# A change to a kernel

A Trainium2 kernel in Tile. Each change is traced through the code before it is run; then its result is given, and at the end why.

## The inputs

From the reference program:

~~~python
D_MODEL = 1024
BATCH = 1
SEQ = 256
DEPTH = 4
N_MIXERS = 3
N_GDN = (DEPTH + 2) // 3
N_SB = (DEPTH + 1) // 3
N_DSA = DEPTH // 3
D_FF = 2816
NORM_EPS = 1e-6
ROPE_THETA = 500000.0
Q_BLOCK = 128
GDN_HEADS = 8
GDN_HEAD_DIM = 128
GDN_DIM = GDN_HEADS * GDN_HEAD_DIM
GDN_CONV = 4
GDN_CHUNK = 64
GDN_IN = 4 * GDN_DIM + 2 * GDN_HEADS
SB_HEADS = 8
SB_HEAD_DIM = 128
SB_DIM = SB_HEADS * SB_HEAD_DIM
DSA_HEADS = 8
DSA_Q_RANK = 384
DSA_KV_RANK = 256
DSA_ROPE_DIM = 32
DSA_NOPE_DIM = 96
DSA_QK_DIM = DSA_ROPE_DIM + DSA_NOPE_DIM
DSA_V_DIM = 128
DSA_IDX_HEADS = 8
DSA_IDX_DIM = 64
DSA_TOPK_MAX = 256
DSA_IN = DSA_Q_RANK + DSA_KV_RANK + DSA_ROPE_DIM + DSA_IDX_DIM + DSA_IDX_HEADS
DEPTH_2 = 2
GRID_W = 64
CTX_LEN = 256
N_SUB = 3
NA_HEADS = 8
NA_HEAD_DIM = 64
NA_KH = 8
NA_KW = 16
ML_HEADS = 4
ML_HEAD_DIM = 128
ML_CHUNK = 128
ROPE_THETA_2 = 10000.0
SG_CHUNK = 128
SG_WIDTH = 2048
SG_GROUPS = 8
NA_WIDTH = NA_HEADS * NA_HEAD_DIM
ML_WIDTH = ML_HEADS * ML_HEAD_DIM
def setup_inputs(seed=0):
    out = dict(first_inputs(seed))
    for name, value in second_inputs(seed + 1).items():
        if name != "x":
            out[name + "_2"] = value
    return out
def setup_inputs(seed=0):
    import zlib
    import numpy as np
    out = dict(_drawn_inputs(seed))
    spreads = {}
    factors = {'dsa_cq_norm': 3.309,
     'dsa_ckv_norm': 8.0,
     'dsa_kidx_norm': 3.391,
     'na_rpb_2': 47.613,
     'ml_head_g_2': 8.0,
     'sg_ln_g_2': 8.0,
     'sg_ln_b_2': 40.959,
     'sg_b_s_2': 3.888}
    for name, (base, spread) in spreads.items():
        noise = np.random.default_rng([zlib.crc32(name.encode()), seed]).standard_normal(out[name].shape)
        drawn = base * np.exp(spread * noise) if base else spread * noise
        out[name] = jnp.asarray(drawn.astype(out[name].dtype))
    for name, factor in factors.items():
        out[name] = (out[name] * factor).astype(out[name].dtype)
    return out
~~~

## The kernel

This version passes the check below. Parts that the changes do not touch are left out, as marked.

~~~python
import math
from contextlib import ExitStack, contextmanager
import numpy as np
import concourse.bacc as bacc
import concourse.bass as bass
import concourse.tile as tile
from concourse import bass_utils, mybir
F32 = mybir.dt.float32
F32R = mybir.dt.float32r
AF = mybir.ActivationFunctionType
ALU = mybir.AluOpType
AX = mybir.AxisListType
PSUM = bass.MemoryType.PSUM
D = 1024
# ... lines 15 to 20 stand in the diff
    for cols in groups:
        width = sum(w for _, w in cols)
        nk = min(2 * (1024 // width), rows // 128)
        out.append([(k0, min(nk, rows // 128 - k0), cols)
                    for k0 in range(0, rows // 128, nk)])
    return out
def weave(main, other, every):
    n = 0
    for _ in main:
        n += 1
        if n % every == 0:
            next(other, None)
    for _ in other:
        pass
# ... lines 35 to 39 left out
def window_bias(rpb):
    rows, width, kw = 4, 64, 16
    cols = np.arange(width)
    first = np.clip(cols - kw // 2, 0, width - kw)
    out = np.full((8, rows, width, rows, width), NEG, rpb.dtype)
    for i in range(rows):
        for a in range(rows):
            for q in range(width):
# ... lines 48 to 50 left out
class Weights:
    def __init__(self, net, name, array, groups):
        rows = array.shape[0]
# ... lines 54 to 58 left out
        for g in self.groups:
            self.first.append(i)
            for k0, nk, cols in g:
                width = sum(w for _, w in cols)
                at = 0
                view = packed[i, :, :nk * width].reshape(128, nk, width)
                for c0, w in cols:
                    view[:, :, at:at + w] = array[k0 * 128:(k0 + nk) * 128, c0:c0 + w].reshape(
                        nk, 128, w).transpose(1, 0, 2)
                    at += w
                i += 1
        self.ap = net.input(name, packed)
class Net:
    def __init__(self, nc, inputs):
# ... lines 73 to 82 stand in the diff
        return self.nc.dram_tensor(name, array.shape, mybir.dt.from_np(array.dtype),
                                   kind="ExternalInput").ap()
    def start(self, tc, ctx):
        self.tc = tc
        nc = self.nc
        pool = lambda name, bufs, **k: ctx.enter_context(tc.tile_pool(name=name, bufs=bufs, **k))
        self.cp = pool("consts", 1)
        self.rawp = pool("raw", 3)
        self.hip = pool("whi", 4)
        self.lop = pool("wlo", 4)
        self.p4 = pool("slot4", 17)
        self.p2 = pool("slot2", 10)
        self.p1 = pool("slot1", 15)
        self.sp = pool("small", 30)
        self.gp = pool("gates", 2)
# ... lines 98 to 104 stand in the diff
        blk = np.arange(32)
        tables = {
            "ident": part == free,
            "ones": np.ones((128, 128)),
            "le": part <= free,
            "lt": part < free,
            "gt": part > free,
            "ge": part >= free,
            "ident32": part % 32 == blk[None, :],
        }
        tables["after"] = (part < free) * NEG
        tables["before"] = (part > free) * NEG
        for b in (1, 2, 4, 8, 16):
            r, c = part % 32 // b, blk[None, :] // b
            tables[f"level{b}"] = (c % 2 == 1) & (r == c - 1)
        width = sum(v.shape[1] for v in tables.values())
        src = self.input("c_tables", np.concatenate([v.astype(np.float32) for v in tables.values()], 1))
        self.tables = self.cp.tile([128, width], F32, name="tables")
        nc.sync.dma_start(self.tables, src)
        at = 0
        for k, v in tables.items():
            setattr(self, k, self.tables[:, at:at + v.shape[1]])
            at += v.shape[1]
        self.mhalf = self.cp.tile([128, 1], F32, name="mhalf")
        nc.vector.memset(self.mhalf, -0.5)
    def t4(self, shape, name="a", dtype=F32):
        return self.p4.tile(shape, dtype, name=self.uid(name), tag="s4")
    def t2(self, shape, name="b", dtype=F32):
        return self.p2.tile(shape, dtype, name=self.uid(name), tag="s2")
    def t1(self, shape, name="c", dtype=F32):
        return self.p1.tile(shape, dtype, name=self.uid(name), tag="s1")
    def ts(self, n, name="s"):
        return self.sp.tile([128, n], F32, name=self.uid(name), tag="sm")
    def bank(self, shape=(128, 512), name="p"):
        return self.ps.tile(list(shape), F32, name=self.uid(name), tag="ps")
    def uid(self, s):
        self.n += 1
        return f"{s}_{self.n}"
    def wload(self, w, g, u0=0, u1=None):
        nc = self.nc
        out = []
        for j, (k0, nk, cols) in list(enumerate(w.groups[g]))[u0:u1]:
            width = sum(c for _, c in cols)
            n = nk * width
            raw = self.rawp.tile([128, 2048], F32, name=self.uid("raw"), tag="raw")
            nc.sync.dma_start(raw[:, :n], w.ap[w.first[g] + j][:, :n])
            step = -(-nk // 2)
            for a in range(0, nk, step):
                kn = min(step, nk - a)
                hi = self.hip.tile([128, kn, width], F32R, name=self.uid("wh"), tag="wh")
                lo = self.lop.tile([128, kn, width], F32R, name=self.uid("wl"), tag="wl")
                part = raw[:, a * width:(a + kn) * width].rearrange("p (k c) -> p k c", k=kn)
                nc.scalar.activation(hi, part, AF.Copy)
                nc.vector.tensor_sub(lo, part, hi)
                out.append((k0 + a, kn, hi, lo))
        return out
    def mm3(self, out, xh, xl, wh, wl, start, stop):
        t = self.nc.tensor
        t.matmul(out, xh, wh, start=start, stop=False)
        t.matmul(out, xh, wl, start=False, stop=False)
        t.matmul(out, xl, wh, start=False, stop=stop)
    def mmk(self, outs, xts, units, c0, c1, first=True, last=True, by_tile=False):
        if by_tile:
            for out, xt in zip(outs, xts):
                self.mmk([out], [xt], units, c0, c1, first, last)
            return
        for j, (k0, nk, hi, lo) in enumerate(units):
            for k in range(nk):
                for out, (xh, xl) in zip(outs, xts):
                    self.mm3(out, xh[:, k0 + k], xl[:, k0 + k], hi[:, k, c0:c1], lo[:, k, c0:c1],
                             first and j == 0 and k == 0,
                             last and j == len(units) - 1 and k == nk - 1)
    def rstd(self, x, n, eps=EPS):
        nc = self.nc
        ss, r = self.ts(1), self.ts(1)
        junk = self.t4([128, x.shape[-1]], "junk")
# ... lines 181 to 187 left out
    def split(self, hi, lo, src):
        self.nc.scalar.activation(hi, src, AF.Copy)
        self.nc.vector.tensor_sub(lo, src, hi)
    def transposed(self, x, nk, gain=None, shift=None, name="xt", into=None):
        nc = self.nc
        hi, lo = into or self.parts(nk, name)
        for k0 in range(0, nk, 4):
            kn = min(4, nk - k0)
            pt = self.bank((128, 4, 128), "pt")
            for k in range(kn):
                nc.tensor.transpose(pt[:, k], x[:, (k0 + k) * 128:(k0 + k + 1) * 128], self.ident)
            if gain is None:
                self.split(hi[:, k0:k0 + kn], lo[:, k0:k0 + kn], pt[:, :kn])
                continue
            if shift is not None:
                full = self.t2([128, 4, 128], "xg")
            for k in range(kn):
                g = gain[:, k0 + k:k0 + k + 1]
                if shift is None:
                    nc.scalar.activation(hi[:, k0 + k], pt[:, k], AF.Copy, scale=g)
                    nc.vector.scalar_tensor_tensor(lo[:, k0 + k], pt[:, k], g, hi[:, k0 + k],
                                                   op0=ALU.mult, op1=ALU.subtract)
                else:
                    b = shift[:, k0 + k:k0 + k + 1]
                    nc.scalar.activation(hi[:, k0 + k], pt[:, k], AF.Identity, scale=g, bias=b)
                    nc.vector.tensor_scalar(full[:, k], pt[:, k], g, b, op0=ALU.mult, op1=ALU.add)
                    nc.vector.tensor_sub(lo[:, k0 + k], full[:, k], hi[:, k0 + k])
        return hi, lo
    def ffn(self, x, xts, rs, wgu, wdn, residual):
        nc = self.nc
        nch = 6
# ... lines 219 to 227 stand in the diff
            else:
                ug = uu = self.wload(wgu, 10)
                width, g0, u0 = 256, 0, 256
            sgs = []
            pgs = [self.bank() for _ in range(NT)]
            self.mmk(pgs, xts, ug, 0, 512, by_tile=c == 0)
            for t in range(NT):
                sg = self.t2([128, width], "sg")
                nc.scalar.activation(sg, pgs[t][:, :width], AF.Silu, scale=1.0 if rs is None else rs[t])
                sgs.append(sg)
            pus = [p[:, width:] for p in pgs]
            if c < 5:
                pus = [self.bank() for _ in range(NT)]
                self.mmk(pus, xts, uu, 0, 512)
            for t in range(NT):
                pu, sg = pus[t], sgs[t]
                h = self.t2([128, width], "h")
                if rs is None:
# ... lines 246 to 248 left out
                hts[c, t] = self.transposed(h, width // 128, name="ht")
        def down(c, n, units, tiles=range(NT)):
            for j, (_, kn, hi, lo) in enumerate(units):
                for k in range(kn):
                    for t in tiles:
                        hh, hl = hts[c, t]
                        kt = kn * j + k
                        s = slice(512 * n, 512 * n + 512) if c == 5 else slice(0, 512)
                        self.mm3(acc[t][n], hh[:, kt], hl[:, kt], hi[:, k, s], lo[:, k, s],
                                 c == 0 and kt == 0, c == 5 and kt == 1)
        chunk(0)
        for c in range(1, nch):
            chunk(c)
            for n in range(2 if c < 5 else 1):
                down(c - 1, n, self.wload(wdn, 2 * (c - 1) + n))
        u4, u5 = self.wload(wdn, 9), self.wload(wdn, 10)
        out = []
        for t in range(NT):
# ... lines 267 to 269 left out
            out.append(residual(x[t], acc[t], t))
        return out
    def accs(self):
        return [[self.acc.tile([128, 512], F32, name=self.uid("acc"), tag="acc") for _ in range(2)]
                for _ in range(NT)]
    def half(self, x, acc, t):
        xn = self.t4([128, D], "x")
        for n in range(2):
            s = slice(n * 512, n * 512 + 512)
            self.nc.vector.scalar_tensor_tensor(xn[:, s], acc[n], 0.5, x[:, s],
                                                op0=ALU.mult, op1=ALU.add)
        return xn
    def ffn_weights(self, name, gu, down):
        groups = []
        for c in range(5):
            groups += [[(512 * c, 512)], [(FF + 512 * c, 512)]]
        groups.append([(2560, 256), (FF + 2560, 256)])
        wgu = Weights(self, name + "_gu", gu, groups)
        wdn = DownWeights(self, name + "_dn", down)
        return wgu, wdn
    def cols(self, name, rows):
        a = np.concatenate([r.reshape(-1, 128) for r in rows], 0).T
        ap = self.input(name, a)
        t = self.cp.tile([128, a.shape[1]], F32, name=name)
        self.nc.sync.dma_start(t, ap)
        return t
    def rms_ffn(self, x, gain, wgu, wdn):
        xts = [self.transposed(x[t], 8, gain) for t in range(NT)]
        rs = [self.rstd(x[t], D) for t in range(NT)]
        return self.ffn(x, xts, rs, wgu, wdn, self.half)
    def load_x(self, name, a):
        ap = self.input(name, a)
        out = []
        for t in range(NT):
            xt = self.t4([128, D], "x")
            self.nc.sync.dma_start(xt, ap[t * 128:(t + 1) * 128])
            out.append(xt)
        return out
    def normed(self, x, gain):
        xts = [self.transposed(x[t], 8, gain) for t in range(NT)]
        rs = [self.rstd(x[t], D) for t in range(NT)]
        self.fresh = True
        return rs, xts
    def project(self, w, g, xts, use, tiles=range(NT)):
        units = self.wload(w, g)
        width = sum(c for _, c in w.groups[g][0][2])
        ps = [self.acc.tile([128, width], F32, name=self.uid("pj"), tag="acc") for _ in tiles]
        self.mmk(ps, [xts[t] for t in tiles], units, 0, width, by_tile=self.fresh)
        self.fresh = False
        for t, p in zip(tiles, ps):
            use(t, p)
    def project_out(self, w, xts, x, residual):
        acc = self.accs()
        for n in range(2):
            last = len(w.groups[n])
            for u in range(0, last, 2):
                units = [(k0 % 8, *more) for k0, *more in self.wload(w, n, u, u + 2)]
                parts = [xt[u // 2] if isinstance(xt, list) else xt for xt in xts]
                self.mmk([a[n] for a in acc], parts, units, 0, 512, u == 0, u + 2 == last,
                         by_tile=n == 1 and u + 2 == last)
        return [residual(x[t], acc[t], t) for t in range(NT)]
    def full(self, x, acc, t):
        xn = self.t4([128, D], "x")
        for n in range(2):
            s = slice(n * 512, n * 512 + 512)
            self.nc.vector.tensor_add(xn[:, s], acc[n], x[:, s])
        return xn
    def halves(self, name, array):
        return Weights(self, name, array, [[(c, 512)] for c in range(0, array.shape[1], 512)])
    @contextmanager
    def table_of_log_and_exp(self, after):
        if self.log_exp is None and after is not None:
            with self.tc.issue_after(after.ins):
                self.log_exp = self.nc.scalar.preload_act_table_set("natural_log_exp_and_others")
        with self.tc.issue_after(self.log_exp.ins):
            yield
    def stick_breaking(self, x, gain, w_in, w_out):
        nc = self.nc
        rs, xts = self.normed(x, gain)
        qt, kt, v = [None] * 2, [None] * 2, [None] * NT
        for t in range(NT):
            v[t] = self.t4([128, 8, 128], "v")
        def heads(g, scale):
            dst = self.t4([128, 4, 256], "qk")
            def use(t, p):
                nat = self.t2([128, 512], "nat")
                nc.scalar.activation(nat, p, AF.Copy, scale=rs[t])
# ... lines 357 to 362 left out
        ots = [self.parts(8, "ot") for _ in range(NT)]
# ... lines 364 to 368 left out
        def breaks(g, h):
            z = self.bank((128, 384), "z")
            nc.tensor.matmul(z[:, :256], kt[g][:, h, :128], qt[g][:, h, :], start=True, stop=True)
            nc.tensor.matmul(z[:, 256:], kt[g][:, h, 128:], qt[g][:, h, 128:], start=True, stop=True)
# ... lines 373 to 391 left out
        def attend(g, h):
# ... lines 393 to 396 left out
            for t in range(NT):
                hi, lo = ots[t]
                self.split(hi[:, hs], lo[:, hs], o[:, t * 128:(t + 1) * 128])
        def values(g):
            def use(t, p):
                nc.scalar.activation(v[t][:, 4 * g:4 * g + 4].rearrange("p a b -> p (a b)"), p,
                                     AF.Copy, scale=rs[t])
            self.project(w_in, 4 + g, xts, use)
# ... lines 405 to 410 stand in the diff
            for h in range(4):
                attend(g, h)
        return self.project_out(w_out, ots, x, self.full)
    def gdn(self, x, gain, j):
        nc, inp = self.nc, self.inputs
        H = 8
        w_in = Weights(self, f"gdn_in{j}", inp["gdn_w_in"][j],
                       [[(c, 512)] for c in range(0, 4096, 512)] + [[(4096, 16)]])
        w_out = self.halves(f"gdn_out{j}", inp["gdn_w_out"][j])
        conv = self.small_input(f"gdn_conv{j}",
                                inp["gdn_conv"][j].reshape(4, 24, 128).transpose(2, 1, 0))
        rows = self.small_input(f"gdn_rows{j}", np.broadcast_to(np.concatenate(
            [inp["gdn_a_log"][j], inp["gdn_dt_bias"][j], inp["gdn_norm"][j]]), (128, 144)))
        a_log, dt_bias, norm = rows[:, :8], rows[:, 8:16], rows[:, 16:]
        rs, xts = self.normed(x, gain)
# ... lines 426 to 454 left out
        for t in range(NT):
            ht = slice(t * 8, t * 8 + 8)
            gm = self.t4([128, H, 128], "gm")
            nc.vector.tensor_mul(gm, self.le[:, None, :].to_broadcast([128, H, 128]), wide(g[:, ht]))
# ... lines 459 to 465 left out
            dec.append(d)
            dec_b.append(db)
        kq = [[self.t4([128, 4, 2, 128], "kq") for _ in range(2)] for _ in range(NT)]
        def conv_group(g6, table, g2=None, which=0):
            nat = [self.t2([128, 512], "nat") for _ in range(NT)]
            def use(t, p):
                nc.scalar.activation(nat[t], p, AF.Copy, scale=rs[t])
            self.project(w_in, g6, xts, use)
            ys = []
            for pr in range(2):
# ... lines 476 to 481 left out
                for c in range(2):
                    taps = conv[:, 4 * g6 + 2 * pr + c, :]
                    nc.scalar.activation(y[:, c], pt[:, c], AF.Copy, scale=taps[:, 3:4])
# ... lines 485 to 487 left out
                with self.tc.issue_after(table.ins):
                    if g2 is None:
                        nc.scalar.activation(y, y, AF.Silu)
                    else:
                        for t in range(NT):
                            nc.scalar.activation(kq[t][g2][:, 2 * pr:2 * pr + 2, which, :],
                                                 y[:, :, t * 128:(t + 1) * 128], AF.Silu)
                ys.append(y)
# ... lines 496 to 519 left out
        def products(g2):
            g4 = slice(4 * g2, 4 * g2 + 4)
# ... lines 522 to 529 left out
            for pr in range(2):
                for t in range(NT):
# ... lines 532 to 535 left out
                    hs = slice(4 * g2 + 2 * pr, 4 * g2 + 2 * pr + 2)
                    nc.vector.tensor_mul(lt_[t][:, hs], pk[:, :, 0], lt_[t][:, hs])
                    nc.vector.tensor_mul(qm[t][:, hs], pk[:, :, 1], qm[t][:, hs])
            nc.vector.tensor_mul(ed[:, g4], ed[:, g4], nk[:, 0])
            pt = self.bank((128, 4, 128), "pt")
            for c in range(4):
                nc.tensor.transpose(pt[:, c], kq[0][g2][:, c, 0, :], self.ident)
            nc.vector.tensor_mul(kd[:, g4], pt, ed[:, g4, None].to_broadcast([128, 4, 128]))
        for g2 in range(2):
            conv_group(2 + g2, e_last, g2, 0)
# ... lines 546 to 551 stand in the diff
        def rest():
            for g2 in range(2):
                ys = conv_group(4 + g2, e_last)
                yield
                for t in range(NT):
                    pt = self.bank((128, 4, 128), "pt")
                    for c in range(4):
                        nc.tensor.transpose(pt[:, c], ys[c // 2][:, c % 2, t * 128:(t + 1) * 128], self.ident)
                    nc.vector.tensor_mul(vn[t][:, 4 * g2:4 * g2 + 4], pt, inv_nk[
                        :, 8 * t + 4 * g2:8 * t + 4 * g2 + 4, None].to_broadcast([128, 4, 128]))
                yield
            for g2 in range(2):
                def use(t, p):
                    zt = zs[t][:, 4 * g2:4 * g2 + 4]
                    with self.tc.issue_after(e_last.ins):
                        nc.scalar.activation(flat(zt), p, AF.Silu, scale=rs[t])
                    nc.vector.tensor_mul(zt, zt, norm[:, None, :].to_broadcast([128, 4, 128]))
# ... lines 569 to 574 stand in the diff
        os_ = vn
# ... lines 576 to 581 stand in the diff
                    ks = self.bank((128, 4, 128), "ks")
                    for h in range(4 * n, 4 * n + 4):
                        nc.tensor.matmul(ks[:, h % 4], key(h, t, 0), state[:, h], start=True, stop=True)
                    rhs = self.t2([128, 4, 128], "r")
                    nc.vector.tensor_mul(rhs, ks, wide4(ec[:, hs]))
                    nc.vector.tensor_sub(rhs, vn[t][:, hs], rhs)
                pu = self.bank((128, 4, 128), "pu")
# ... lines 589 to 604 left out
                if t == 0:
                    nc.scalar.activation(os_[t][:, hs], po, AF.Copy)
# ... lines 607 to 609 left out
        for t in range(NT):
# ... lines 611 to 615 left out
            yts.append(self.transposed(flat(o), 8, name="yt"))
        return self.project_out(w_out, yts, x, self.full)
    def head_rstd(self, o, nh, eps=EPS):
        nc = self.nc
        d = o.shape[-1]
# ... lines 621 to 627 left out
    def inverses(self, lts):
        nc = self.nc
        H = 8
        quads = [slice(32 * c, 32 * c + 32) for c in range(4)]
# ... lines 632 to 642 left out
        for lt in lts:
# ... lines 644 to 646 left out
            diag.append(ld)
            us.append(None)
        for level in (1, 2, 4, 8, 16):
            mask = getattr(self, f"level{level}")
            for t, ld in enumerate(diag):
# ... lines 652 to 655 left out
                else:
                    px, py = self.bank((128, H, 32), "px"), self.bank((128, H, 32), "py")
                    tiles(px, pt, flipped(us[t]))
                    xs = small("xs")
                    nc.scalar.activation(xs, px, AF.Copy)
                    tiles(py, xs, us[t])
                    nc.vector.tensor_sub(new, us[t], py)
                us[t] = new
                yield
        for lt, u32 in zip(lts, us):
            t32 = flipped(u32)
            px, py = self.bank((128, H, 32), "px"), self.bank((128, H, 64), "py")
            xs = small("xs")
# ... lines 669 to 675 left out
            for a, b in pairs:
                nc.scalar.activation(xs[b], px[b], AF.Copy)
            for h in range(H):
                for a, b in pairs:
                    nc.tensor.matmul(py[b, h, :32], u32[b, h], xs[b, h], start=True, stop=True)
                    nc.tensor.matmul(py[a, h, 32:], xs[b, h], u32[b, h], start=True, stop=True)
            for c, q in enumerate(quads):
                at = slice(32 * (c % 2), 32 * (c % 2) + 32)
# ... lines 684 to 689 left out
            yield
            lo, hi = slice(0, 64), slice(64, 128)
            px, py = self.bank((128, H, 64), "px"), self.bank((128, H, 64), "py")
            xs = self.t2([128, H, 64], "xs")
            u = lt
            for h in range(H):
                nc.tensor.matmul(px[hi, h], lt[lo, h, hi], t64[lo, h], start=True, stop=True)
            nc.scalar.activation(xs[hi], px[hi], AF.Copy)
            for h in range(H):
                nc.tensor.matmul(py[lo, h], xs[hi, h], u64[hi, h], start=True, stop=True)
            nc.gpsimd.memset(u[hi, :, lo], 0.0)
            nc.vector.tensor_copy(u[lo, :, lo], u64[lo])
            nc.vector.tensor_copy(u[hi, :, hi], u64[hi])
            nc.vector.tensor_scalar(u[lo, :, hi], py[lo], -1.0, None, op0=ALU.mult)
# ... lines 704 to 711 left out
    def dsa(self, x, gain):
        nc, inp = self.nc, self.inputs
        H, TOPK = 8, 64
# ... lines 715 to 729 left out
        rs, xts = self.normed(x, gain)
# ... lines 731 to 766 left out
        def queries(t, p):
            nc.scalar.activation(cq[t], p, AF.Copy, scale=rs[t])
# ... lines 769 to 774 left out
        def index(t, p):
            qi = self.t2([128, H, 64], "qi")
            nc.scalar.activation(qi.rearrange("p a b -> p (a b)"), p, AF.Copy, scale=rq[t])
# ... lines 778 to 784 left out
        def select(t):
# ... lines 786 to 788 left out
            for h in range(H):
                half = slice(64 * (h % 2), 64 * (h % 2) + 64)
# ... lines 791 to 799 left out
                if h % 4 == 3:
                    yield
# ... lines 802 to 804 left out
            src, dst = score, other
            for _ in range(TOPK // 8):
                m8 = self.ts(8)
                nc.vector.max(m8, src)
                nc.vector.match_replace(dst, m8, src, -3e38)
                src, dst = dst, src
            yield
            pen = keep[:, 0:128] if t == 0 else keep[:, 128:384]
            nc.vector.tensor_scalar(pen, src, -2e38, NEG, op0=ALU.is_gt, op1=ALU.mult)
# ... lines 814 to 820 left out
        qt = [self.t4([128, 4, 256], "qt") for _ in range(2)]
        kt = [self.t4([128, 4, 256], "kt") for _ in range(2)]
        v = [self.t4([128, H, 128], "v") for _ in range(NT)]
        def flip(nat, dst, t, s):
# ... lines 825 to 827 left out
            nc.scalar.activation(dst[:, :, t * 128:(t + 1) * 128], pt, AF.Copy, scale=s)
        def head_queries(g):
            def use(t, p):
                nat, src = self.t2([128, 4, 128], "qn"), self.t1([128, 4, 32], "qs")
                p = p.rearrange("p (a b) -> p a b", a=4)
                nc.scalar.activation(nat, p, AF.Copy, scale=rq[t])
                nc.vector.tensor_copy(src, nat[:, :, :32])
                rotate(nat, src, t, 16, 0)
                flip(nat, qt[g], t, scale)
            self.project(w_uq, g, cqts, use)
        def head_keys(g):
            def use(t, p):
                nat = self.t2([128, 4, 128], "kn")
                nc.scalar.activation(nat[:, :, 32:], p.rearrange("p (a b) -> p a b", a=4), AF.Copy, scale=rkv[t])
                nc.vector.tensor_copy(nat[:, :, :32], krope[:, t, None, :].to_broadcast([128, 4, 32]))
                flip(nat, kt[g], t, 1.0)
            self.project(w_uk, g, ckts, use)
        def head_values(g):
            def use(t, p):
                nc.scalar.activation(v[t][:, 4 * g:4 * g + 4].rearrange("p a b -> p (a b)"), p,
                                     AF.Copy, scale=rkv[t])
            self.project(w_uv, g, ckts, use)
        ots = [self.parts(8, "ot") for _ in range(NT)]
        probs = {}
        def scores(h):
            g, hh = divmod(h, 4)
            z = self.bank((128, 384), "z")
            nc.tensor.matmul(z[:, :128], qt[g][:, hh, :128], kt[g][:, hh, :128], start=True, stop=True)
            nc.tensor.matmul(z[:, 128:], qt[g][:, hh, 128:], kt[g][:, hh, :], start=True, stop=True)
# ... lines 857 to 859 left out
            for t in range(NT):
                c = slice(0, 128) if t == 0 else slice(128, 384)
# ... lines 862 to 864 left out
            for t in range(NT):
                c = slice(0, 128) if t == 0 else slice(128, 384)
                nc.vector.tensor_scalar(s[:, c], s[:, c], d[:, t:t + 1], None, op0=ALU.mult)
        def flips(h):
# ... lines 869 to 873 left out
            nc.scalar.activation(probs[h], pt, AF.Copy)
        def attend(h):
# ... lines 876 to 879 left out
            for t in range(NT):
                hi, lo = ots[t]
                self.split(hi[:, h], lo[:, h], o[:, t * 128:(t + 1) * 128])
        def selections():
            for t in range(NT):
                yield from select(t)
        def heads():
            for make in (head_queries, head_keys, head_values):
                for g in range(2):
# ... lines 889 to 905 stand in the diff
                x = self.stick_breaking(x, gain, self.halves("sb_in", inp["sb_w_in"][j]),
# ... lines 907 to 912 stand in the diff
    def cols_input(self, name, array):
        ap = self.input(name, array)
        t = self.cp.tile(list(array.shape), F32, name=name)
        self.nc.sync.dma_start(t, ap)
# ... lines 917 to 926 stand in the diff
                [inp["b_mod_2"][l].reshape(72, 128).T, inp["norm_g_2"][l].reshape(24, 128).T], 1))
            terms = {0: 9, 1: 0 if l else 5}
            for m in terms:
                if terms[m]:
                    self.mods[l, m] = self.cp.tile([128, 72], F32, name=f"mod{l}{m}")
            sums = {}
            def finish(m, j, n):
                out = self.mods[l, m][:, 24 * j:24 * j + 8 * n]
                p = self.bank((128, 24))[:, :8 * n]
                for q in range(4):
                    nc.tensor.matmul(p[32 * q:32 * q + 32], self.ident32,
                                     sums[m].rearrange("p (c q) -> p q c", q=4)[:, q, :8 * n],
                                     start=True, stop=True)
                nc.vector.tensor_add(out, p, b[:, 24 * j:24 * j + 8 * n])
                s = out[:, 8:16]
                nc.vector.scalar_tensor_tensor(s, s, 1.0, b[:, 72 + 8 * j:80 + 8 * j],
                                               op0=ALU.add, op1=ALU.mult)
            for term in range(9):
                who = [m for m in terms if term < terms[m]]
                if term % 3 == 0:
                    for m in who:
                        sums[m] = self.mp.tile([128, 96], F32, name=self.uid("msum"), tag="ms", bufs=3)
                for n in range(2):
                    accs = [self.mp.tile([128, 512], F32, name=self.uid("ma"), tag="ma") for _ in who]
                    for u, (k0, nk, _) in enumerate(w.groups[2 * term + n]):
                        for a in range(0, nk, 2):
                            raw = self.gp.tile([128, 2, 512], F32, name=self.uid("mr"), tag="gate")
                            nc.sync.dma_start(raw, w.ap[w.first[2 * term + n] + u][
                                :, a * 512:a * 512 + 1024].rearrange("p (k c) -> p k c", k=2))
                            for m, acc in zip(who, accs):
                                for k in range(2):
                                    c = cond[:, 8 * m + k0 + a + k:8 * m + k0 + a + k + 1]
                                    if k0 + a + k == 0:
                                        nc.vector.tensor_scalar(acc, raw[:, k], c, None, op0=ALU.mult)
# ... lines 961 to 976 stand in the diff
        out = self.gp.tile([128, D], F32, name=self.uid("gate"), tag="gate")
        for n in range(2):
            d = self.t2([128, 4, 128], "dg")
            nc.vector.tensor_mul(d, self.ident[:, None, :].to_broadcast([128, 4, 128]),
                                 col[:, 4 * n:4 * n + 4, None].to_broadcast([128, 4, 128]))
            p = self.bank()
# ... lines 983 to 996 stand in the diff
        def residual(x, acc, t):
            xn = self.t4([128, D], "x")
            for n in range(2):
                s = slice(n * 512, n * 512 + 512)
                self.nc.vector.tensor_mul(xn[:, s], acc[n], gate[:, s])
                self.nc.vector.tensor_add(xn[:, s], xn[:, s], x[:, s])
            return xn
        return residual
# ... lines 1005 to 1018 stand in the diff
        x = self.even_mixer(x, ctx, mw)
        x = self.modulated_ffn(x, 0, 0, 2, fw[0, 1])
        x = self.modulated_ffn(x, 1, 0, 0, fw[1, 0])
        x = self.spatial_gating(x)
        x = self.modulated_ffn(x, 1, 0, 2, fw[1, 1])
        return self.final(x, "final_g_2")
    def final(self, x, name):
        nc = self.nc
        g = self.t4([128, D], "fg")
        nc.sync.dma_start(g, self.input(name + "_rows", np.broadcast_to(self.inputs[name], (128, D))))
        out = []
        for t in range(NT):
            r = self.rstd(x[t], D)
            o = self.t4([128, D], "x")
            nc.vector.scalar_tensor_tensor(o, x[t], r, g, op0=ALU.mult, op1=ALU.mult)
            out.append(o)
        return out
    def spatial_gating(self, x):
        nc, inp = self.nc, self.inputs
        w_in = self.halves("sg_in", inp["sg_w_in_2"][0])
        w_out = self.halves("sg_out", inp["sg_w_out_2"][0])
        lng = self.input("sg_ln", np.broadcast_to(
            np.concatenate([inp["sg_ln_g_2"][0], inp["sg_ln_b_2"][0]]), (128, 4096)))
        bs = self.small_input("sg_b", inp["sg_b_s_2"][0].T)
        xts = self.modulated(x, 1, 0, 1)
        self.fresh = True
        ws = self.t4([128, 8, 128], "ws")
        nc.sync.dma_start(ws, self.input("sg_ws", inp["sg_w_s_2"][0].transpose(1, 0, 2)))
        wst = self.t4([128, 8, 128], "wst")
        for n in range(2):
# ... lines 1049 to 1051 left out
            nc.scalar.activation(wst[:, 4 * n:4 * n + 4], pt, AF.Copy)
        uv = [[self.t4([128, 1024], "uv") for _ in range(4)] for _ in range(NT)]
# ... lines 1054 to 1059 left out
        gain = [self.t4([128, 1024], "lng") for _ in range(2)]
        bias = [self.t4([128, 1024], "lnb") for _ in range(2)]
# ... lines 1062 to 1064 left out
        yts = [[None, None] for _ in range(NT)]
        for t in range(NT):
# ... lines 1067 to 1073 left out
            for n in range(2):
# ... lines 1075 to 1078 left out
                for h in range(2):
                    pm = self.bank()
                    for g in range(2):
                        c = slice(256 * g, 256 * g + 256)
# ... lines 1083 to 1091 left out
    def even_weights(self):
        inp = self.inputs
        w = Weights(self, "mix_in", inp["mix_w_in_2"][0],
                    [[(c, 512)] for c in range(0, 3584, 512)] + [[(3584, 16)]])
        b = self.cols_input("ml_gate_b", np.broadcast_to(inp["ml_gate_b_2"][0].reshape(16), (128, 16)))
# ... lines 1097 to 1115 left out
    def even_context(self, xc, mw):
        nc = self.nc
        w, b = mw
        xts = self.modulated(xc, 0, 1, 1)
# ... lines 1120 to 1124 left out
        vb = [self.t4([128, 4, 129], "vbx") for _ in range(NT)]
        self.project(w, 1, xts, lambda t, p: self.flipped_heads(p, kx, t, 1.0))
        self.project(w, 2, xts, lambda t, p: nc.scalar.activation(vx[:, t], p, AF.Copy))
        self.project(w, 4, xts, lambda t, p: nc.scalar.activation(
            kb[:, t].rearrange("p a b -> p (a b)"), p, AF.Copy, scale=128 ** -0.5))
        def values(t, p):
            nc.vector.memset(vb[t][:, :, 128:], 1.0)
            nc.scalar.activation(vb[t][:, :, :128], p.rearrange("p (a b) -> p a b", a=4), AF.Copy)
# ... lines 1133 to 1174 left out
        nc.scalar.activation(nat, p, AF.Copy, scale=scale)
# ... lines 1176 to 1181 left out
    def even_mixer(self, x, ctx, mw):
        nc, inp = self.nc, self.inputs
# ... lines 1184 to 1194 left out
        xts = self.modulated(x, 0, 0, 1)
# ... lines 1196 to 1203 left out
        def rotated(dst, scale):
            def use(t, p):
                src, nat = self.t2([128, 4, 64, 2], "src"), self.t2([128, 4, 64, 2], "nat")
# ... lines 1207 to 1370 left out
        def att_read(i):
# ... lines 1372 to 1381 left out
            if h % 2:
                for t in range(NT):
                    hi, lo = ots[t]
                    self.split(hi[:, j], lo[:, j], o[:, t * 128:(t + 1) * 128])
        for t in range(NT):
# ... lines 1387 to 1389 left out
            hi, lo = ots[t]
# ... lines 1391 to 1405 left out
def launch(inputs, program, out_shapes):
    nc = bacc.Bacc("TRN2", target_bir_lowering=False, num_devices=1)
    net = Net(nc, inputs)
    outs = [nc.dram_tensor(f"out_{i}", s, F32, kind="ExternalOutput").ap()
# ... lines 1410 to 1415 left out
def kernel(**inputs):
    inputs = {name: np.asarray(a) for name, a in inputs.items()}
# ... lines 1418 to 1423 left out
~~~

## The check

Each version is built for the chip and then run in the instruction-level simulator with its race detector on. The run must end, and the outputs must be finite and agree with the reference within bounds. A version can fail by a data race, a semaphore race, a deadlock, NaN or inf, wrong values, a read of memory that it has not written, or a refusal by the build. The simulator fills memory that was never written with NaN and refuses most reads of bytes that still belong to an earlier tile. Tile gives a tile its slot at its first write; tiles of one tag take their slots in the order in which the code first writes them, while other ready work may be reordered; a deadlock over slots is found when the kernel is built.

## Change 1, to the kernel above

~~~diff
--- before.py
+++ after.py
@@ -15,6 +15,8 @@
 NT = 2
 FF = 2816
 EPS = 1e-6
+FILL = (1, 0, 1, 2, 4)
+QUOTA = (2, 1, 1, 2)
 NEG = -1e30
 def units_of(rows, groups):
     out = []
@@ -73,10 +75,10 @@
         self.nc = nc
         self.inputs = inputs
         self.arrays = {}
-        self.n = 0
+        self.n = self.quota = 0
         self.mods = {}
         self.fresh = False
-        self.background = iter(())
+        self.background = self.filler = iter(())
     def input(self, name, array):
         array = np.ascontiguousarray(array)
         self.arrays[name] = array
@@ -98,7 +100,6 @@
         self.mp = pool("modacc", 2)
         self.acc = pool("acc", 4, space=PSUM)
         self.cx = pool("context", 6)
-        self.cx.tile([128, D], F32, name="probe", tag="cx")
         self.ps = pool("ps", 4, space=PSUM)
         i = np.arange(128)
         part, free = i[:, None], i[None, :]
@@ -219,9 +220,9 @@
         acc = self.accs()
         hts = {}
         def chunk(c):
-            if c:
-                for _ in range(4):
-                    next(self.background, None)
+            for n in range(5 if c else 0):
+                if next(self.background, True) and c == 5:
+                    break
             if c < 5:
                 ug, uu = self.wload(wgu, 2 * c), self.wload(wgu, 2 * c + 1)
                 width, g0, u0 = 512, 0, 0
@@ -405,6 +406,7 @@
         for g in range(2):
             qt[g] = heads(g, 128 ** -0.5)
             kt[g] = heads(2 + g, 1.0)
+            self.fill(FILL[3])
             skewed(4, lambda h: breaks(g, h), lambda h: weights(g, h))
         for g in range(2):
             values(g)
@@ -546,6 +548,7 @@
             squares(g2, 0)
             conv_group(g2, e_last, g2, 1)
             squares(g2, 1)
+            self.fill(FILL[0])
             products(g2)
         vn = [self.t4([128, H, 128], "vn") for _ in range(NT)]
         zs = [self.t4([128, H, 128], "z") for _ in range(NT)]
@@ -569,6 +572,7 @@
                 self.project(w_in, 6 + g2, xts, use)
                 yield
         weave(self.inverses(lt_), rest(), 2)
+        self.fill(FILL[1])
         wide4 = lambda a: a[:, :, None].to_broadcast([128, 4, 128])
         state = self.t4([128, H, 128], "state")
         inv = us = lt_
@@ -576,6 +580,7 @@
         key = lambda h, t, which: kq[t][h // 4][:, h % 4, which, :]
         for t in range(NT):
             for n in range(2):
+                self.fill(FILL[2])
                 hs = slice(4 * n, 4 * n + 4)
                 rhs = vn[t]
                 if t:
@@ -889,17 +894,19 @@
                     make(g)
                     yield
         weave(heads(), selections(), 1)
+        self.fill(FILL[4])
         skewed(H, scores, flips, attend)
         return self.project_out(w_out, ots, x, self.full)
     def first_block(self, x):
         inp = self.inputs
-        self.background = self.modulation()
+        self.prepare()
         for i in range(4):
             kind, j = i % 3, i // 3
             gains = self.cols(f"gains{i}", [inp["ffn1_norm"][i], inp["mix_norm"][i], inp["ffn2_norm"][i]])
             before = self.ffn_weights(f"ffn1_{i}", inp["ffn1_w_gu"][i], inp["ffn1_w_down"][i])
             x = self.rms_ffn(x, gains[:, :8], *before)
             gain = gains[:, 8:16]
+            self.quota = QUOTA[i]
             if kind == 0:
                 x = self.gdn(x, gain, j)
             elif kind == 1:
@@ -907,6 +914,8 @@
                                         self.halves("sb_out", inp["sb_w_out"][j]))
             else:
                 x = self.dsa(x, gain)
+            while self.quota:
+                self.fill()
             after = self.ffn_weights(f"ffn2_{i}", inp["ffn2_w_gu"][i], inp["ffn2_w_down"][i])
             x = self.rms_ffn(x, gains[:, 16:], *after)
         return self.final(x, "final_norm")
@@ -917,10 +926,10 @@
         return t
     def modulation(self):
         nc, inp = self.nc, self.inputs
+        yield True
         cond = self.cols_input("cond", np.concatenate(
             [inp["c_2"].reshape(8, 128).T, inp["c_ctx_2"].reshape(8, 128).T], 1))
         nc.scalar.activation(cond, cond, AF.Silu)
-        yield
         for l in range(2):
             w = Weights(self, f"w_mod{l}", inp["w_mod_2"][l], [[(c, 512)] for c in range(0, 9216, 512)])
             b = self.cols_input(f"b_mod{l}", np.concatenate(
@@ -961,16 +970,19 @@
                                     else:
                                         nc.vector.scalar_tensor_tensor(acc, raw[:, k], c, acc,
                                                                        op0=ALU.mult, op1=ALU.add)
-                            yield
+                            if k0 + a < 6:
+                                yield False
                     for m, acc in zip(who, accs):
                         flip = self.mp.tile([128, 512], F32, name=self.uid("mf"), tag="mf", bufs=1)
                         nc.vector.transpose(flip, acc)
                         at = 16 * (term % 3 * 2 + n)
                         nc.vector.tensor_reduce(sums[m][:, at:at + 16],
                                                 flip.rearrange("p (b j) -> p b j", j=32), axis=AX.X, op=ALU.add)
-                for m in who:
-                    if term % 3 == 2 or term == terms[m] - 1:
-                        finish(m, term // 3, term % 3 + 1)
+                    if n:
+                        for m in who:
+                            if term % 3 == 2 or term == terms[m] - 1:
+                                finish(m, term // 3, term % 3 + 1)
+                    yield True
     def gate_rows(self, l, m, j):
         nc = self.nc
         col = self.mods[l, m][:, 24 * j + 16:24 * j + 24]
@@ -983,14 +995,77 @@
             nc.tensor.matmul(p, self.ones, d.rearrange("p a b -> p (a b)"), start=True, stop=True)
             nc.scalar.activation(out[:, 512 * n:512 * n + 512], p, AF.Copy, scale=1.0 if j == 1 else 0.5)
         return out
-    def modulated(self, x, l, m, j):
+    def fill(self, n=1):
+        for _ in range(n):
+            if self.quota and next(self.filler, True):
+                self.quota -= 1
+    def context_ffn(self, wgu, wdn):
+        nc = self.nc
+        src = self.input("ctx", self.inputs["ctx_2"][0])
+        def load(t):
+            x = self.t4([128, D], "cx")
+            nc.sync.dma_start(x, src[t * 128:(t + 1) * 128])
+            return x
+        part = lambda shape, dtype: self.cx.tile(shape, dtype, name=self.uid("cx"), tag="cx")
+        xts = [(part([128, 8, 128], F32R), part([128, 8, 128], F32R)) for _ in range(NT)]
+        self.modulated([load(t) for t in range(NT)], 0, 1, 0, xts)
+        out = [part([128, D], F32) for _ in range(NT)]
+        yield False
+        def product(g):
+            ps = [self.acc.tile([128, 512], F32, name=self.uid("cp"), tag="acc") for _ in range(NT)]
+            self.mmk(ps, xts, self.wload(wgu, g), 0, 512)
+            return ps
+        for c in range(6):
+            width = 512 if c < 5 else 256
+            sgs = [self.mp.tile([128, width], F32, name=self.uid("cs"), tag="ma") for _ in range(NT)]
+            ps = product(2 * c)
+            for t in range(NT):
+                nc.scalar.activation(sgs[t], ps[t][:, :width], AF.Silu)
+            ps = [p[:, width:] for p in ps]
+            if c < 5:
+                yield False
+                ps = product(2 * c + 1)
+            hts = []
+            for t in range(NT):
+                nc.vector.tensor_mul(sgs[t], ps[t], sgs[t])
+                ht = self.gp.tile([128, 2, width // 128, 128], F32R, name=self.uid("ch"), tag="gate")
+                hts.append(self.transposed(sgs[t], width // 128, into=(ht[:, 0], ht[:, 1])))
+            yield False
+            units = None
+            for n in range(2):
+                if units is None or c < 5:
+                    units = self.wload(wdn, 2 * c + n)
+                ps = [self.acc.tile([128, 512], F32, name=self.uid("cd"), tag="acc") for _ in range(NT)]
+                s = slice(512 * n, 512 * n + 512)
+                for j, (_, kn, hi, lo) in enumerate(units):
+                    for k in range(kn):
+                        for t in range(NT):
+                            hh, hl = hts[t]
+                            kt = kn * j + k
+                            w = s if c == 5 else slice(0, 512)
+                            self.mm3(ps[t], hh[:, kt], hl[:, kt], hi[:, k, w], lo[:, k, w],
+                                     kt == 0, kt == width // 128 - 1)
+                for t in range(NT):
+                    if c == 0:
+                        nc.scalar.activation(out[t][:, s], ps[t], AF.Copy)
+                    else:
+                        nc.vector.tensor_add(out[t][:, s], ps[t], out[t][:, s])
+                if c < 5:
+                    yield n == 1
+        gate = self.gate_rows(0, 1, 0)
+        for t in range(NT):
+            x = load(t)
+            nc.vector.tensor_mul(out[t], out[t], gate)
+            nc.vector.tensor_add(out[t], out[t], x)
+        self.context = out
+    def modulated(self, x, l, m, j, into=(None, None)):
         xts = []
         for t in range(NT):
             r = self.rstd(x[t], D)
             xs = self.t4([128, D], "xs")
             self.nc.vector.tensor_scalar(xs, x[t], r, None, op0=ALU.mult)
             mod = self.mods[l, m][:, 24 * j:24 * j + 16]
-            xts.append(self.transposed(xs, 8, mod[:, 8:], mod[:, :8]))
+            xts.append(self.transposed(xs, 8, mod[:, 8:], mod[:, :8], into=into[t]))
         return xts
     def gated(self, l, m, j):
         gate = self.gate_rows(l, m, j)
@@ -1005,14 +1080,19 @@
     def modulated_ffn(self, x, l, m, j, weights):
         xts = self.modulated(x, l, m, j)
         return self.ffn(x, xts, None, *weights, self.gated(l, m, j))
+    def prepare(self):
+        inp = self.inputs
+        self.fw = {(l, i): self.ffn_weights(f"ffn_2_{l}{i}", inp["ffn_w_in_2"][l, i], inp["ffn_w_out_2"][l, i])
+                   for l in range(2) for i in range(2)}
+        self.background = self.modulation()
+        self.filler = self.context_ffn(*self.fw[0, 0])
     def second_block(self, x):
         nc, inp = self.nc, self.inputs
-        fw = {(l, i): self.ffn_weights(f"ffn_2_{l}{i}", inp["ffn_w_in_2"][l, i], inp["ffn_w_out_2"][l, i])
-              for l in range(2) for i in range(2)}
-        for _ in self.background:
-            pass
-        xc = self.load_x("ctx", inp["ctx_2"][0])
-        xc = self.modulated_ffn(xc, 0, 1, 0, fw[0, 0])
+        fw = self.fw
+        for rest in (self.background, self.filler):
+            for _ in rest:
+                pass
+        xc = self.context
         mw = self.even_weights()
         ctx = self.even_context(xc, mw)
         x = self.modulated_ffn(x, 0, 0, 0, fw[0, 0])
~~~

### Trace

1. Hunks in order.
- Constants `FILL`, `QUOTA`; `self.quota`, `self.filler`.
- The unwritten "probe" tile of tag "cx" goes; pool "context" has 6 slots.
- `chunk(c)`: five pulls of `background` per chunk, with an early break at c == 5.
- `fill` calls in `stick_breaking`, `gdn` (three places), `dsa`; a drain loop on `quota` after each mixer.
- `modulation`: a first `yield True` before `cond`; the last K step no longer yields; `finish` moves under `if n`; `yield True` ends each group.
- New `context_ffn`: tags "cx", "ma", "gate", "acc", "ps", "s4", "s2", "sm", "raw", "wh", "wl".
- `modulated(into=...)`, `prepare`, `second_block` reads `self.context`.

2. Yields of `modulation`. `units_of(1024, width 512)`: nk = min(2·2, 8) = 4, so k0 = 0, 4 and k0+a = 0, 2, 4, 6. Three `yield False` (0, 2, 4), then one `yield True`: four yields per group (term, n). Yield 1 is the opening True; group g ends at yield 1+4g. There are 18 groups per layer, 36 in all.

3. Pulls per FFN. Chunks 1 to 4 pull 5 each, 20 in all; chunk 5 pulls until the first True, at most 5.
- FFN 1 (ffn1_0): 20 pulls reach yield 20; yield 21 = 1+4·5 is True, break. Five groups done.
- FFN 2: start at 21, 20 pulls reach 41 (True, group 10); chunk 5 pulls 42, 43, 44, 45 and breaks at 45, group 11.
- FFN 3 to 6: six groups each, 17, 23, 29, 35.
- FFN 7: group 36, then exhaustion; `next(..., True)` returns the default.
Every FFN leaves the generator at a group boundary, so the `accs` of tag "ma" have been read by `nc.vector.transpose(flip, acc)` and no "mr" tile is pending. That frees "ma" and "gate" for the filler.

4. When does the filler first run? `first_block` sets `self.quota = QUOTA[0] = 2` after ffn1_0 and calls `gdn`. There `self.fill(FILL[0])` with n = 1 and quota 2 calls `next(self.filler, True)` at g2 = 0. The first segment of `context_ffn` runs `self.modulated([load(t) ...], 0, 1, 0, xts)`.

5. What does that segment read? `mod = self.mods[l, m][:, 24 * j:24 * j + 16]` with l = 0, m = 1, j = 0: columns 0:16, shift 0:8 and scale 8:16. The key exists, since `terms = {0: 9, 1: 5}` at l = 0 creates `self.mods[0, 1]` on the second pull.

6. Who writes those columns before that read? Only `finish`: `nc.vector.tensor_add(out, p, b[...])` into `self.mods[l, m][:, 24*j:24*j + 8*n]`. It is called under `if n:` when `term % 3 == 2 or term == terms[m] - 1`; for m = 1 that is term 2 or term 4. Groups run (0,0), (0,1), (1,0), (1,1), (2,0), (2,1). The fifth group is (2,0); `finish(1, 0, 3)` sits in the sixth, (2,1). Step 3 shows FFN 1 stopping at yield 21, the end of the fifth group.

7. Recount, since the finding turns on one group. Chunk 1: yields 1 (T), 2, 3, 4, 5 (T, group 1). Chunk 2: 6, 7, 8, 9 (T, group 2), 10. Chunk 3: 11, 12, 13 (T, group 3), 14, 15. Chunk 4: 16, 17 (T, group 4), 18, 19, 20. Chunk 5: 21 (T, group 5), break. Without the opening yield the 20 pulls would end on group 5 and chunk 5 would finish group 6; the opening `yield True` costs exactly that group. Does the unchanged constant `w.groups[2 * term + n]` fit four steps? Its loops give two units times two halves, consistent with `k0 + a < 6`. Lines of `ffn` outside the diff that are left out (246 to 248, 267 to 269) lie in the h product and the final `down`; no further pull is printed, nor one in `gdn`.

8. Consequence. In program order the reads in `transposed`, `nc.scalar.activation(hi[:, k0 + k], pt[:, k], AF.Identity, scale=g, bias=b)` and `nc.vector.tensor_scalar(full[:, k], pt[:, k], g, b, ...)`, come before any write of `mod01`. No column of that tile has been written at all: the first write falls in ffn2_0, after the mixer. Tile derives its dependences from access history, so the later write is ordered after these reads and the reads have no producer. The tile comes from the constants pool under its own name, so its bytes were never written by anything. Whether the builder itself refuses a read of a tile with no write is not shown in the printed lines, and the Trainium skill does not say. If it runs, the gain and shift are unwritten bytes, and NaN would go into `xts`, all of `out`, and through `even_context` into the output.

9. Remaining places: quota. The filler yields False after the opening segment; each c < 5 yields F, F, F, T. Quota 2 in layer 0 covers c = 0, 1; layer 1 covers c = 2; layer 2 c = 3; layer 3 c = 4, then c = 5 yields F once and runs to the end, where the default True takes quota from 1 to 0. 2+1+1+2 = 6 Trues match five yields plus exhaustion, so `while self.quota` ends.

10. Tag "cx": four `xts` parts of 8·128·4 = 4096 B plus two `out` of 4096 B, six tiles for six slots; the probe was also 4096 B, so the space is unchanged. Whether other lines of `even_context` use "cx" is left out.

11. Tags "ma" and "gate". `sgs` take both "ma" slots and `ht` (2·4·128·4 = 4096 B) both "gate" slots across yields. Each mixer ends at a True, after the last read of `sgs` and `hts`, so the background of the next FFN finds them free. At c = 5 `gate_rows` allocates after the `hts` are read. Whether `small_input` holds a "gate" slot through a mixer is left out.

12. Tag "acc". `product` writes two banks and they are read within the same segment: Silu before `yield False`, and at c = 5 `ps[t][:, 256:]` is read with no yield between. The down banks are read before `yield n == 1`. No fill point lies inside `project`.

13. Down indices. c < 5: group 2c+n, kt 0..3, stop at 3; c = 5: group 10 loaded once, kt 0..1, `w = s`, as in `down`. `out[t][:, s]` is written by Copy at c = 0 before the adds. `gate_rows(0, 1, 0)` reads columns 16:24 in layer 3, long after the sixth group, and the result x + 0.5·gate·acc matches `gated`.

14. Tag "s4". The opening segment adds two "cx" loads, `xs` and `junk` in `gdn`, where x (2), `kq` (2 of its 4 are written by then), decay tiles and possibly the `parts` are live against 17 slots. `parts` and the decay lines are left out, so the total cannot be formed; a slot deadlock is possible but not shown.

15. Weighing. The read of `mods[0, 1][:, 0:16]` before its only writer follows from printed lines and holds on every schedule; it is met in the first mixer. The slot pressure of step 14 is only possible. The forecast is a read of never-written memory, with NaN or a build refusal as the alternative forms in which it may be reported.

Verdict before the run: it reads memory that it has not written, or goes out of bounds (chance of passing: 4 in 100).

### Result

The version read memory that it had not written, or went out of bounds.

~~~text
RuntimeError: Attempt to read data for sbuf tensor mod01_348 (id: 52) accessed memory that's uninitialized
~~~

## Trying a fix

Steps 6 and 7 found it: `mod01_348` is `self.mods[0, 1]`, read by the filler after five groups, although `finish(1, 0, 3)` stands in the sixth. The first `ffn` must reach yield 25, and later ones must keep six groups; requiring `n` at the break supplies both.

~~~diff
--- before.py
+++ after.py
@@ -222,5 +222,5 @@
         def chunk(c):
             for n in range(5 if c else 0):
-                if next(self.background, True) and c == 5:
+                if next(self.background, True) and c == 5 and n:
                     break
             if c < 5:
~~~

In FFN 1, chunk 5 passes yield 21 at n = 0 and breaks at 25, group 6. FFN 2 makes 20 pulls to 45 and breaks at 49, group 12; FFN 6 ends at 145, group 36. Every filler call again meets a group boundary. No tile is added, but what follows the opening segment's read inside `gdn`, never simulated past the error, could still hide a second fault; the left-out lines leave that open. Chance of passing: 86 in 100.

The patched version passed the check.

The run confirms that a sixth group before the first filler call cures the fault; the patched version was not run on a chip. It gives up no part of the change: chunk 5 of the first `ffn` only pulls one group more. The cause's "must keep six groups" is false: a group boundary is enough, since `second_block` drains the rest. Dropping the opening `yield True` in `modulation` would also mend the count.

## Why change 1 failed

The rule, from the code and the message, is that a generator that alone writes a tile's columns must pass the line that writes them before any other code reads those columns. Before the change, `for _ in self.background: pass` stood ahead of the context's `modulated_ffn` call and ran every writer first.

A chip would be harmed too (not run): leftover SBUF bytes would scale and shift the context.

The trace in hindsight. Steps 6 and 7 decided the case, and both hold.

The result settles the doubt in step 8: the build accepted the read and the simulator refused it. The slot pressure of step 14 was no fault, since the patched version runs the same `context_ffn` and passes.

Steps 7, 10, 11 and 14 rested partly on left-out lines and said so. Step 13 took the groups of `DownWeights` from the `down` code and did not say that the class is not printed.

To carry over. When a change moves a reader of a background generator's tiles ahead of the loop that drains the generator, number the yields, count the pulls before the new read, and check that they pass the line that writes those columns.
